# A change to a kernel

A Trainium2 kernel in raw Bass. Each change is traced through the code before it is run; then its result is given, and at the end why.

## The inputs

From the reference program:

~~~python
D_MODEL = 1024
BATCH = 1
SEQ = 512
DEPTH = 2
DEC_BATCH = 8
DEC_SEQ = 8
PAST_LEN = 2048
PAGE_SIZE = 128
N_MIXERS = 2
N_MLSTM = (DEPTH + 1) // 2
N_SWA = DEPTH // 2
MLSTM_HEADS = 4
MLSTM_DV = D_MODEL // MLSTM_HEADS
MLSTM_DK = MLSTM_DV // 2
MLSTM_CHUNK = 64
SWA_HEAD_DIM = 64
SWA_HEADS = D_MODEL // SWA_HEAD_DIM
SWA_KV_HEADS = 4
SWA_GROUP = SWA_HEADS // SWA_KV_HEADS
WINDOW = 128
ROT_DIM = SWA_HEAD_DIM // 4
ROPE_THETA = 500000.0
D_FF = 2816
CONV_W = 3
EPS = 1e-6
kernel_name = 'hybrid_mlstm_swa_convglu_step'
_drawn_inputs = setup_inputs
def setup_inputs(seed: int = 0) -> dict:
    key = jax.random.key(seed)
    ks = jax.random.split(key, 24)
    f32 = jnp.float32
    nrm = lambda k, shape, s: jax.random.normal(k, shape, f32) * s
    w_buf = min(WINDOW, PAST_LEN)
    mlstm_in_width = 2 * MLSTM_HEADS * MLSTM_DK + 2 * MLSTM_HEADS * MLSTM_DV + 2 * MLSTM_HEADS
    swa_in_width = (SWA_HEADS + 2 * SWA_KV_HEADS) * SWA_HEAD_DIM
    b_gates = jnp.concatenate([
        nrm(ks[0], (N_MLSTM, MLSTM_HEADS), 0.1),
        3.0 + nrm(ks[1], (N_MLSTM, MLSTM_HEADS), 0.1)], axis=-1)
    return {
        'x_prompt': nrm(ks[2], (BATCH, SEQ, D_MODEL), 1.0),
        'x_sample': nrm(ks[3], (DEC_BATCH, DEC_SEQ, D_MODEL), 1.0),
        'state_mlstm_C': nrm(ks[4], (N_MLSTM, DEC_BATCH, MLSTM_HEADS, MLSTM_DK, MLSTM_DV), 0.1),
        'state_mlstm_n': nrm(ks[5], (N_MLSTM, DEC_BATCH, MLSTM_HEADS, MLSTM_DK), 0.5),
        'state_mlstm_m': nrm(ks[6], (N_MLSTM, DEC_BATCH, MLSTM_HEADS), 1.0),
        'cache_swa_k': nrm(ks[7], (N_SWA, DEC_BATCH, w_buf, SWA_KV_HEADS, SWA_HEAD_DIM), 1.0),
        'cache_swa_v': nrm(ks[8], (N_SWA, DEC_BATCH, w_buf, SWA_KV_HEADS, SWA_HEAD_DIM), 1.0),
        'state_ffn_conv': nrm(ks[9], (DEPTH, DEC_BATCH, CONV_W - 1, D_FF), 1.0),
        'norm_mix': 1.0 + nrm(ks[10], (DEPTH, D_MODEL), 0.02),
        'norm_ffn': 1.0 + nrm(ks[11], (DEPTH, D_MODEL), 0.02),
        'w_mlstm_in': nrm(ks[12], (N_MLSTM, D_MODEL, mlstm_in_width), D_MODEL ** -0.5),
        'b_mlstm_gates': b_gates,
        'mlstm_head_norm': 1.0 + nrm(ks[13], (N_MLSTM, MLSTM_HEADS * MLSTM_DV), 0.02),
        'w_mlstm_out': nrm(ks[14], (N_MLSTM, MLSTM_HEADS * MLSTM_DV, D_MODEL), (MLSTM_HEADS * MLSTM_DV) ** -0.5),
        'w_swa_qkv': nrm(ks[15], (N_SWA, D_MODEL, swa_in_width), D_MODEL ** -0.5),
        'swa_q_norm': 1.0 + nrm(ks[16], (N_SWA, SWA_HEAD_DIM), 0.02),
        'swa_k_norm': 1.0 + nrm(ks[17], (N_SWA, SWA_HEAD_DIM), 0.02),
        'swa_sinks': nrm(ks[18], (N_SWA, SWA_HEADS), 0.5),
        'w_swa_out': nrm(ks[19], (N_SWA, SWA_HEADS * SWA_HEAD_DIM, D_MODEL), (SWA_HEADS * SWA_HEAD_DIM) ** -0.5),
        'w_ffn_up': nrm(ks[20], (DEPTH, D_MODEL, 2 * D_FF), D_MODEL ** -0.5),
        'ffn_conv_w': nrm(ks[21], (DEPTH, CONV_W, D_FF), CONV_W ** -0.5),
        'ffn_conv_b': nrm(ks[22], (DEPTH, D_FF), 0.02),
        'w_ffn_down': nrm(ks[23], (DEPTH, D_FF, D_MODEL), D_FF ** -0.5),
    }
def setup_inputs(seed=0):
    import zlib
    import numpy as np
    out = dict(_drawn_inputs(seed))
    spreads = {}
    factors = {'mlstm_head_norm': 4.544,
     'swa_q_norm': 8.0,
     'swa_k_norm': 2.834,
     'swa_sinks': 64.0,
     'ffn_conv_b': 4.068}
    for name, (base, spread) in spreads.items():
        noise = np.random.default_rng([zlib.crc32(name.encode()), seed]).standard_normal(out[name].shape)
        drawn = base * np.exp(spread * noise) if base else spread * noise
        out[name] = __import__('jax').numpy.asarray(drawn.astype(out[name].dtype))
    for name, factor in factors.items():
        out[name] = (out[name] * factor).astype(out[name].dtype)
    return out
~~~

## The kernel

This version passes the check below. Parts that the changes do not touch are left out, as marked.

~~~python
import concourse.bass as bass
from concourse import mybir
from contextlib import ExitStack
D = 1024
SEQ = 512
NB, TB = 8, 8
NS = NB * TB
T = SEQ + NS
HALF = T // 2
KD = D // 128
FF = 2816
KF = FF // 128
TT = 5
ROWS = [128, 128, 128, 128, NS]
MH, DK, DV = 4, 128, 256
# ... lines 16 to 19 left out
WSCALE = 64.0
NEG = -1.0e30
KEYS = WIN + NS
RING = 4
# ... lines 24 to 40 left out
COFF = {}
# ... lines 42 to 49 left out
def build(nc, I, O):
# ... lines 51 to 53 left out
    with ctx:
# ... lines 55 to 65 left out
        wH = sb("wH", [128, RING, 1024], f16)
        wL = sb("wL", [128, RING, 1024], f16)
# ... lines 68 to 71 left out
        sqsum, rstd = three[:, 0:T], three[:, TT * DV:]
# ... lines 73 to 78 left out
        ident, ones, eps = const("ident"), const("ones"), const("eps")
# ... lines 80 to 89 left out
        so = sb("so", [128, 4, T], into=ph)
# ... lines 91 to 107 left out
        GM = sb("GM", [4, T], into=early)
# ... lines 109 to 129 left out
        nnew = sb("nnew", [128, 36], into=ph)
        nrow = kts[0:36, 0:DK]
# ... lines 132 to 139 left out
        both = ExitStack()
# ... lines 141 to 179 left out
        PS = ctx.enter_context(nc.psum_tensor("PS", [128, 8, 512], f32))
        def pair(p):
            return PS[:, 2 * p:2 * p + 2, 0:HALF]
        def halves(ap):
            return ap.rearrange("p (a b) -> p a b", a=2)
# ... lines 185 to 188 left out
        hi_ready, lo_ready, unit_used = sem("hi_ready"), sem("lo_ready"), sem("unit_used")
# ... lines 190 to 194 left out
        chains = {"A": 0, "V": 0}
        def link(which, eng, ins):
            s = {"A": chA, "V": chV}[which]
            chains[which] += 1
            ins.then_inc(s, 1)
            eng.wait_ge(s, chains[which])
        nrm = {s: sem("norm_" + s) for s in ("ps", "rs", "tmp", "hi", "lo")}
        free = {s: sem(s + "_free") for s in ("qk", "v", "o", "qkv")}
# ... lines 203 to 209 stand in the diff
                                              "pt", "o", "os", "ob", "oh", "ol", "cz", "kz")}
        dKV = sem("dKV")
        ff = [{s: sem(f"ffn{i}_{s}") for s in ("hist", "gate", "tail", "acc", "half", "conv", "u",
                                               "gelu", "h32", "hH", "hL")} for i in range(2)]
        res = {s: (sem(s + "_res_x"), sem(s + "_res_sq")) for s in ("mout", "sout", "down0", "down1")}
# ... lines 215 to 221 left out
        def unit(name, i, u):
            n0 = SEG0[name]
            return n0 + 4 * i + u, u % RING, n0 // RING + i + u // RING
        def ahead(n):
            return n[0] + RING, n[1], n[2] + 1
        def split_act(act, n):
            num, slot, turn = n
            act.wait_ge(staged[slot], (turn + 1) * 16)
            if not (isinstance(num, int) and num < RING):
                act.wait_ge(unit_used, num - (RING - 1))
            nc.scalar.activation(wH[:, slot, :], stage[:, slot, :], ACT.Copy, scale=WSCALE).then_inc(hi_ready, 1)
        def split_dve(dve, n):
            num, slot, turn = n
            dve.wait_ge(hi_ready, num + 1)
            nc.vector.scalar_tensor_tensor(out=wL[:, slot, :], in0=stage[:, slot, :], scalar=WSCALE,
                                           in1=wH[:, slot, :], op0=ALU.mult,
                                           op1=ALU.subtract).then_inc(lo_ready, 1)
        THREE = [(0, 0), (0, 1), (1, 0)]
        def normed(b, k):
            return (hnH, hnL)[b][:, k, :]
        def gated(b, k):
            return (hmH, hmL)[b][:, k, :] if k < 6 else (hnH, hnL)[b][:, k, :]
# ... lines 244 to 247 left out
        def fm_unit(pe, n, ks, xs, out, first, last, k_wait=None, done=True, at=0):
            num, slot, _ = n
            pe.wait_ge(lo_ready, num + 1)
            w = (wH, wL)
            for j, k in enumerate(ks):
                if k_wait is not None:
                    k_wait(k)
                for a, b in THREE:
                    for hf in range(2):
# ... lines 257 to 260 left out
            if done:
                m.then_inc(unit_used, 1)
# ... lines 263 to 270 left out
        def tm_done(eng, name, c, tt):
            if tt < TT - 1:
                eng.wait_ge(tile_done[name], (TT - 1) * c + tt + 1)
            else:
                eng.wait_ge(unit_used, SEG0[name] + 4 * c + 4)
        SX = {"mout": 4, "sout": 4, "down0": 2, "down1": 2}
        def pe_norm(pe, i, name):
            pe.wait_ge(res[name][1], 2 + KD)
# ... lines 279 to 284 left out
        def act_rstd(act, i):
# ... lines 286 to 288 left out
            nc.scalar.activation(rstd[:, :], rstd[:, :], ACT.Exp, scale=-0.5).then_inc(nrm["rs"], 1)
        def residual(dve, name, m, p):
            nc.vector.scalar_tensor_tensor(out=halves(xT[:, m, :]), in0=pair(p), scalar=1.0 / WSCALE,
                                           in1=halves(xT[:, m, :]), op0=ALU.mult, op1=ALU.add).then_inc(res[name][0], 1)
        def act_tile(act, name, i, row, m, buf):
            act.wait_ge(res[name][0], m + 1 + SX[name])
            nc.scalar.activation(zH[:, m, :], xT[:, m, :], ACT.Copy, scale=pd[:, m, row:row + 1]).then_inc(nrm["hi"], 1)
            act.wait_ge(res[name][1], m + 1)
            nc.scalar.activation(ntmp[:, buf, :], xT[:, m, :], ACT.Square).then_inc(nrm["tmp"], 1)
        def dve_tile(dve, name, i, row, m, buf):
            dve.wait_ge(nrm["hi"], m + TILES(i) + 1)
            nc.vector.scalar_tensor_tensor(out=zL[:, m, :], in0=xT[:, m, :], scalar=pd[:, m, row:row + 1],
                                           in1=zH[:, m, :], op0=ALU.mult, op1=ALU.subtract).then_inc(nrm["lo"], 1)
            dve.wait_ge(nrm["tmp"], m + TILES(i) + 1)
            dve.wait_ge(res[name][1], m + 2)
            nc.vector.tensor_tensor(sqsum[:, :], sqsum[:, :], ntmp[:, buf, :], ALU.add).then_inc(res[name][1], 1)
        def dve_fm_res(dve, name, i, row, pairs=(0, 1, 2, 3)):
            link("V", dve, nc.vector.memset(sqsum[:, :], 0.0))
            with dve.Fori(0, 2) as it:
                for u in range(4):
                    n = unit(name, it, u)
                    dve.wait_ge(unit_used, n[0] + 1)
# ... lines 311 to 322 left out
        CONV_ROWS = NCO * KF // 4
        def pe_ffn(pe, L):
            up, down, f = f"up{L}", f"down{L}", ff[L]
            def up_two(i, first=False):
                for s in range(2):
                    pe.wait_ge(f["gate"], 2 * i + s + 1)
                    fm_unit(pe, unit(up, i, 2 * s), range(KD), scaled_x, pair(2 * s), True, True,
                            k_wait=(lambda k: pe.wait_ge(nrm["lo"], TILES(2 * L + 1) + k + 1)) if first and s == 0 else None)
# ... lines 331 to 338 left out
            pe.wait_ge(res[from_][0], SX[from_] + 5)
# ... lines 340 to 343 left out
            def two(i, name=down):
                for s in range(2):
                    pe.wait_ge(res[name][0], 2 * i + s + 1)
# ... lines 347 to 366 left out
            for m in range(KD - 1):
                pe.wait_ge(res[down][0], m + 1)
# ... lines 369 to 377 left out
            pe.wait_ge(res[down][0], KD)
            for hf in range(2):
                k0 = 0
                for u in range(4):
                    pe.wait_ge(lo_ready, SEG0[down] + 4 * (KD - 1) + u + 1)
# ... lines 383 to 396 left out
        def stripe(pe, m, tiles=range(TT)):
            pe.wait_ge(res["down1"][0], m + 1 + SX["down1"] + (tiles[0] > 0))
# ... lines 399 to 409 left out
        def act_stripe(act, m, a=0, b=4, n=0):
            act.wait_ge(ytr, m + 1 + n)
            nc.scalar.activation(ytok[:, a:b, 128 * m:128 * (m + 1)],
                                 PS[:, stripe_bank(m, n), 128 * a:128 * b].rearrange("p (a t) -> p a t", t=128),
                                 ACT.Copy).then_inc(yA, 1)
# ... lines 415 to 417 left out
        def act_ffn(act, L):
            up, down, f = f"up{L}", f"down{L}", ff[L]
            act.preload_act_table(ACT.Gelu)
            with act.Fori(0, KF // 2) as i:
                for s in range(2):
# ... lines 423 to 432 left out
                    nc.scalar.activation(hH[:, t, :], h32[:, s, :], ACT.Copy).then_inc(f["hH"], 1)
# ... lines 434 to 444 left out
            for lay in range(2):
                nc.scalar.activation(crow[:, lay, :], PS[0:CONV_ROWS, 4 + lay, :], ACT.Copy).then_inc(cin, 1)
# ... lines 447 to 454 left out
        def dve_ffn(dve, L):
# ... lines 456 to 461 left out
            with dve.Fori(0, KF // 2) as i:
                for s in range(2):
# ... lines 464 to 466 left out
                    dve.wait_ge(unit_used, ng[0] + 1)
# ... lines 468 to 484 left out
                    dve.wait_ge(unit_used, nu[0] + 1)
                    dve.wait_ge(f["hL"], t + 1)
                    nc.vector.scalar_tensor_tensor(out=halves(h32[:, s, :]), in0=pair(2 * s + 1), scalar=1.0 / WSCALE,
                                                   in1=halves(rstd[:, :]), op0=ALU.mult, op1=ALU.mult).then_inc(f["u"], 1)
# ... lines 489 to 498 left out
            def two(i):
                for s in range(2):
# ... lines 501 to 503 left out
                    dve.wait_ge(unit_used, SEG0[down] + 8 * i + 4 * s + 4)
# ... lines 505 to 511 left out
            for m in range(KD):
# ... lines 513 to 515 left out
                if m < KD - 1:
                    dve.wait_ge(unit_used, SEG0[down] + 4 * m + 4)
                    residual(dve, down, m, m % 2)
                else:
                    for hf in range(2):
                        dve.wait_ge(last_half, hf + 1)
                        x = xT[:, m, HALF * hf:HALF * (hf + 1)]
                        nc.vector.scalar_tensor_tensor(out=x, in0=pair(1)[:, hf, :], scalar=1.0 / WSCALE, in1=x,
                                                       op0=ALU.mult, op1=ALU.add).then_inc(res[down][0], 1)
# ... lines 525 to 611 left out
        MOUT_PAIR = (0, 3, 1, 2)
# ... lines 613 to 619 left out
        def _(pe):
# ... lines 621 to 634 left out
            def first_unit():
                pe.wait_ge(xA, 3)
                pe.wait_ge(lo_ready, 1)
                for hf in range(2):
                    pe.wait_ge(nrm["lo"], 3 + 2 * hf)
# ... lines 640 to 645 left out
                m.then_inc(unit_used, 1)
# ... lines 647 to 655 left out
            def token_factors():
                pe.wait_ge(par_in, 1)
                pe.wait_ge(x_diag, 1)
                for tt in range(TT):
                    lo, hi = 128 * tt, 128 * tt + ROWS[tt]
# ... lines 661 to 684 left out
            for j in range(3, 7):
                pe.wait_ge(free["qk"], j - 2)
# ... lines 687 to 689 left out
            pe.wait_ge(free["qk"], 7)
            def gate_columns():
# ... lines 692 to 701 left out
                nc.tensor.transpose(PS[:, 5, 64:96], n0r[:, :], ident[0:32, 0:32]).then_inc(gsem["tr"], 1)
                pe.wait_ge(free["qk"], 8)
# ... lines 704 to 711 left out
            for c in range(2):
                if c:
                    gate_columns()
                for u in range(4):
                    if c:
                        keys_turn(u)
                    num, slot, _ = unit("v", c, u)
                    pe.wait_ge(lo_ready, num + 1)
                    for tt in range(TT):
                        if u == 0:
                            pe.wait_ge(free["v"], TT * c + tt + 1)
# ... lines 723 to 729 left out
                        if tt == TT - 1:
                            m.then_inc(unit_used, 1)
# ... lines 732 to 734 left out
            def gate_tile(t):
                if t == 0:
                    pe.wait_ge(hsem["nraw"], 2)
                elif t % 2:
                    pe.wait_ge(free["o"], t)
                else:
                    pe.wait_ge(hsem["f"], t // 2)
                fm_unit(pe, unit("o", t // 4, t % 4), range(KD), normed, pair(2), True, True)
            def sample_weights():
                pe.wait_ge(free["v"], TT + 10)
                pe.wait_ge(gsem["kts"], 1)
                for h in range(MH):
                    nc.tensor.matmul(PS[0:NS, 3, NS * h:NS * (h + 1)], sel16[:, 128 * h:128 * h + NS],
                                     R16[:, SEQ:T], start=(h == 0), stop=False, skip_group_check=True)
                for h in range(MH):
                    nc.tensor.matmul(PS[0:NS, 3, NS * h:NS * (h + 1)], ident16[0:NS, 0:NS], bm16[:, :],
                                     start=False, stop=(h == MH - 1), skip_group_check=True)
                for h in range(MH):
                    m = nc.tensor.matmul(PS[0:NS, 3, 256 + NS * h:256 + NS * (h + 1)], kT[:, h, SEQ:T],
                                         qT[:, h, SEQ:T], start=False, stop=True, skip_group_check=True)
                m.then_inc(hsem["ss"], 1)
                for h in range(MH):
                    m = nc.tensor.matmul(PS[:, 4, NB * h:NB * (h + 1)], kts[:, 128 * h:128 * (h + 1)], wsm[:, h, :],
                                         start=(h == 0), stop=True, skip_group_check=True)
                m.then_inc(hsem["nraw"], 1)
            def head_scores(h):
                if h == 0:
                    pe.wait_ge(free["v"], TT + 8)
                    pe.wait_ge(gsem["parts"], 1)
                    pe.wait_ge(hsem["pad"], 1)
# ... lines 765 to 771 left out
                nc.tensor.matmul(PS[:, 0, :], sel, R16[:, 0:SEQ], start=True, stop=False)
                nc.tensor.matmul(PS[:, 0, :].rearrange("p (i t) -> p i t", i=4), ident16[:, :],
                                 cm16[:, :].unsqueeze(1).to_broadcast([128, 4, 128]), start=False,
                                 stop=True).then_inc(hsem["d"], 1)
                for i in range(4):
# ... lines 777 to 784 stand in the diff
                        pe.wait_ge(hsem["csi"], 2 * h)
                    nc.tensor.matmul(PS[:, 6 + i % 2, 0:DV + 1], kw[:, i, 128 * h:128 * (h + 1)], vM[:, i, h, :],
                                     start=True, stop=True).then_inc(hsem["u"], 1)
            def head_old_memories(h):
# ... lines 789 to 801 left out
            def head_values(h):
                hb = h % 2
                pe.wait_ge(hsem["w"], h + 1)
                pe.wait_ge(free["o"], 2 * h + 2)
# ... lines 806 to 818 left out
                m.then_inc(hsem["num"], 1)
# ... lines 820 to 831 left out
            def head_turn(h):
# ... lines 833 to 837 left out
                for e in range(2):
                    for tt in range(4):
                        nc.tensor.transpose(PS[:, long[e], 128 * tt:128 * (tt + 1)],
                                            ftok[:, tt, 128 * e:128 * (e + 1)], ident)
                    m = nc.tensor.transpose(PS[:, short, 128 * e:128 * (e + 1)], ftok[:, 4, 128 * e:128 * (e + 1)], ident)
                m.then_inc(hsem["t"], 1)
            head_scores(0)
            sample_weights()
# ... lines 846 to 853 stand in the diff
                head_old_memories(h)
                head_samples(h, 0)
                head_values(h)
                head_samples(h, 1)
            def mout_part(u, ks, k_wait=None):
                fm_unit(pe, unit("mout", 0, u), ks, gated, pair(MOUT_PAIR[u]), ks[0] == 0, ks[-1] == KD - 1,
                        k_wait=k_wait, done=(ks[-1] == KD - 1), at=ks[0])
            def gated_ready(k):
                pe.wait_ge(hsem["lo"], k + 1)
            pe.wait_ge(res["mout"][0], 2)
# ... lines 864 to 878 stand in the diff
            pe_ffn(pe, 0)
            def column_sums():
                pe.wait_ge(res["down0"][1], 2 + KD)
                for tt in range(TT):
# ... lines 883 to 885 left out
            def group(g):
# ... lines 887 to 891 left out
                if kind == "cache":
                    for q in range(4):
                        J, b = divmod(4 * args + q, NB)
                        m = nc.tensor.transpose(PS[:, group_bank(g), 128 * q:128 * (q + 1)],
                                                Kc[:, b, 128 * J:128 * (J + 1)], ident)
                elif kind == "q":
# ... lines 898 to 900 left out
                    for q in range(4):
                        m = nc.tensor.transpose(
                            PS[:, group_bank(g), 128 * q:128 * q + r],
                            qtok[0:r, tt, 512 * c + 128 * q:512 * c + 128 * (q + 1)],
                            ident[0:r, 0:r])
                else:
# ... lines 907 to 909 left out
                    for J in range(2):
                        m = nc.tensor.transpose(PS[:, group_bank(g), 128 * J:128 * J + r],
                                                qtok[0:r, tt, 1024 + 128 * J:1024 + 128 * (J + 1)],
                                                ident[0:r, 0:r])
                m.then_inc(asem["tr"], 1)
            for c in range(3):
                for u in range(4):
# ... lines 917 to 919 left out
                    num, slot, _ = unit("qkv", c, u)
                    pe.wait_ge(lo_ready, num + 1)
                    for tt in range(TT):
                        if u == 0:
                            pe.wait_ge(free["qkv"], TT * c + tt + 1)
                        if c == 0 and u == 0:
                            pe.wait_ge(res["down0"][0], SX["down0"] + (7 if tt < 2 else 8))
                        rows = ROWS[tt]
                        for kk in range(2):
                            if c == 0 and tt == 0:
                                pe.wait_ge(nrm["lo"], TILES(2) + 2 * u + kk + 1)
# ... lines 931 to 935 left out
                        if tt == TT - 1:
                            m.then_inc(unit_used, 1)
# ... lines 938 to 942 left out
            def scores(x):
# ... lines 944 to 946 left out
                else:
                    pe.wait_ge(free["qkv"], TT * 3 + 2 * x + 2)
                b0 = score_banks(x)
                if n >= 0:
                    pe.wait_ge(asem["trA"], 10 + n if J == 0 else 15 + n)
                    lo = 0 if n else 128
# ... lines 953 to 1039 left out
            def out_part(u, ks):
                pe.wait_ge(asem["e"], NI - 1 + u)
                pe.wait_ge(asem["ol"], NI - 4 if ks[0] < 4 else NI - 5 + ks[0])
# ... lines 1043 to 1090 left out
            for t in range(2, 8):
                pe.wait_ge(res["sout"][0], t + 1)
# ... lines 1093 to 1095 left out
        def _(act):
            act.sem_inc(free["qkv"], TT)
# ... lines 1098 to 1101 left out
            def x_high(tt):
                act.wait_ge(nrm["tmp"], tt + 1)
                nc.scalar.activation(x_tile(hnH, tt), x_tile(z32, tt), ACT.Copy).then_inc(nrm["hi"], 1)
                nc.scalar.activation(x_tile(xT, tt), x_turned(tt), ACT.Copy).then_inc(xA, 1)
# ... lines 1106 to 1114 left out
            link("A", act, m)
            link("A", act, nc.scalar.activation(xrs[:, :], xss[:, :], ACT.Ln, bias=eps, scale=1.0 / D))
# ... lines 1117 to 1119 left out
            nc.scalar.activation(gwH[:, :, :], gwS[:, :, :], ACT.Copy, scale=WSCALE).then_inc(gsem["w_hi"], 1)
# ... lines 1121 to 1123 left out
            nc.scalar.activation(halves(rstd[:, :]), pair(3), ACT.Copy).then_inc(nrm["rs"], 1)
            for j in range(3):
                split_act(act, ahead(unit("qk", j // 4, j % 4)))
            act.wait_ge(gsem["in"], 1)
            act.wait_ge(dMisc, 16 * 4)
            link("A", act, nc.scalar.activation(LI[:, :], LI[:, :], ACT.Identity, bias=gb[:, 0:1]))
            link("A", act, nc.scalar.activation(FG[:, :], FG[:, :], ACT.Identity, bias=gb[:, 1:2]))
            link("A", act, nc.scalar.activation(GL[:, :], FG[:, :], ACT.Abs))
            link("A", act, nc.scalar.activation(GL[:, :], GL[:, :], ACT.Exp, scale=-1.0))
            nc.scalar.activation(GL[:, :], GL[:, :], ACT.Ln, bias=ones[0:4, 0:1]).then_inc(gsem["softplus"], 1)
            for j in range(3, 8):
                split_act(act, ahead(unit("qk", j // 4, j % 4)))
# ... lines 1136 to 1141 left out
            for u in range(4):
                split_act(act, ahead(unit("v", 0, u)))
            act.wait_ge(gsem["cols"], 1)
            for j in range(4):
                act.wait_ge(gsem["kt"], j + 1)
                for h in range(MH):
                    m = nc.scalar.activation(kw[:, j, 128 * h:128 * (h + 1)], PS[:, 6 + j % 2, 128 * h:128 * (h + 1)],
                                             ACT.Copy, scale=gcol[:, j, 4 + h:5 + h])
                m.then_inc(gsem["kw"], 1)
                split_act(act, ahead(unit("v", 1, j)))
# ... lines 1152 to 1158 stand in the diff
                nc.scalar.activation(o, o, ACT.Exp, scale=-1.0).then_inc(hsem["so"], 1)
                split_act(act, ahead(unit("o", t // 4, t % 4)))
            def head_exps(h):
                hb = h % 2
                act.wait_ge(hsem["d"], h + 1)
                if h >= 2:
                    act.wait_ge(hsem["num"], h - 1)
# ... lines 1166 to 1169 left out
            def head_high(h):
                for e in range(2):
                    act.wait_ge(hsem["g"], 2 * h + e + 1)
                    nc.scalar.activation(gated(0, 2 * h + e), hs[:, e, :], ACT.Copy).then_inc(hsem["hi"], 1)
# ... lines 1174 to 1176 left out
            for h in range(MH):
# ... lines 1178 to 1188 left out
                act.wait_ge(hsem["num"], h + 1)
# ... lines 1190 to 1196 left out
                m.then_inc(hsem["sq"], 1)
                act.wait_ge(hsem["z"], h + 1)
                link("A", act, nc.scalar.activation(stat[:, 2, :], stat[:, 2, :], ACT.Ln))
                link("A", act, nc.scalar.activation(stat[:, 3, :], stat[:, 2, :], ACT.Exp, scale=-0.5))
                for tt in range(TT):
# ... lines 1202 to 1210 stand in the diff
            def column_rstd():
                act.wait_ge(nrm["ps"], 3)
                tall, short = rcol[:, 0:4], rcol[0:NS, 4:5]
                nc.scalar.activation(tall, PS[:, 5, 0:4], ACT.Ln, bias=eps, scale=1.0 / D)
                link("A", act, nc.scalar.activation(short, PS[0:NS, 5, 4:5], ACT.Ln, bias=eps[0:NS, :], scale=1.0 / D))
                nc.scalar.activation(tall, tall, ACT.Exp, scale=-0.5)
                link("A", act, nc.scalar.activation(short, short, ACT.Exp, scale=-0.5))
                nc.scalar.activation(tall, tall, ACT.Copy, scale=1.0 / WSCALE)
                nc.scalar.activation(short, short, ACT.Copy, scale=1.0 / WSCALE).then_inc(nrm["rs"], 1)
                act.wait_ge(nrm["rs"], 3)
            act.preload_act_table_set("natural_log_exp_and_others")
            def rms(c):
                act.wait_ge(asem["rss"], c + 1)
                r = rss[:, :, 0:8 if c else 4]
                link("A", act, nc.scalar.activation(r, r, ACT.Ln, bias=eps, scale=1.0 / HD))
                nc.scalar.activation(r, r, ACT.Exp, scale=-0.5).then_inc(asem["rs"], 1)
            act.wait_ge(asem["cz"], 2)
            for c in range(3):
                for u in range(3):
# ... lines 1230 to 1234 left out
                    split_act(act, ahead(unit("qkv", c, u)))
# ... lines 1236 to 1243 left out
                for tt in range(TT):
                    tm_done(act, "qkv", c, tt)
                    r = ROWS[tt]
                    for part in range(len(tm_parts(tt))):
# ... lines 1248 to 1252 left out
                        if c < 2:
                            m = nc.scalar.activation(dst, src, ACT.Copy, scale=rcol[0:r, tt:tt + 1])
                    m.then_inc(asem["sq"] if c == 2 else free["qkv"], 1)
                if c < 2:
                    split_act(act, ahead(unit("qkv", c, 3)))
            def exps(x):
# ... lines 1259 to 1262 left out
                for g in range(4):
                    if n >= 0:
                        lo = 0 if n else 128
# ... lines 1266 to 1271 left out
            def out_high(x):
# ... lines 1273 to 1277 left out
                nc.scalar.activation(cols(hnH), src, ACT.Copy).then_inc(asem["oh"], 1)
# ... lines 1279 to 1283 left out
            for x in range(NI):
# ... lines 1285 to 1294 left out
                if n == 0:
                    nc.scalar.activation(PT[:, x % 2, 1, :], PS[:, 5, :], ACT.Copy).then_inc(asem["pt"], 1)
                else:
                    nc.scalar.activation(PT[:, x % 2, :, :], PS[:, 4:6, :], ACT.Copy).then_inc(asem["pt"], 1)
# ... lines 1299 to 1307 left out
        def _(dve):
            dve.sem_inc(free["v"], TT)
            for s in ("mout", "sout"):
                dve.sem_inc(res[s][0], 4)
                dve.sem_inc(res[s][1], 2)
            for L in range(2):
                dve.sem_inc(res[f"down{L}"][0], 2)
                dve.sem_inc(res[f"down{L}"][1], 2)
# ... lines 1316 to 1329 left out
            def x_low(tt):
                dve.wait_ge(nrm["hi"], tt + 1)
                nc.vector.tensor_tensor(x_tile(hnL, tt), x_tile(z32, tt), x_tile(hnH, tt),
                                        ALU.subtract).then_inc(nrm["lo"], 1)
# ... lines 1334 to 1358 left out
            def qk_out(j):
                n = unit("qk", j // 4, j % 4)
                dve.wait_ge(unit_used, n[0] + 1)
                nc.vector.scalar_tensor_tensor(out=halves((qT, kT)[j // 4][:, j % 4, :]), in0=pair(QK_PAIR[j]),
                                               scalar=(1.0 / WSCALE, DK ** -0.5 / WSCALE)[j // 4], in1=halves(rstd[:, :]),
                                               op0=ALU.mult, op1=ALU.mult).then_inc(free["qk"], 1)
# ... lines 1365 to 1377 left out
            link("V", dve, nc.vector.scalar_tensor_tensor(out=GL[:, :], in0=FG[:, :], scalar=0.0, in1=GL[:, :],
                                                          op0=ALU.min, op1=ALU.subtract))
            dve.wait_ge(dMisc, 16 * 4)
            link("V", dve, nc.vector.tensor_tensor_scan(GB[:, :], scanm[:, 0:T], GL[:, :], 0.0,
                                                        ALU.mult, ALU.add))
            link("V", dve, nc.vector.tensor_tensor(LI[:, :], LI[:, :], GB[:, :], ALU.subtract))
            link("V", dve, nc.vector.tensor_copy(GA2[:, :], LI[:, :]))
# ... lines 1385 to 1388 left out
            link("V", dve, nc.vector.tensor_tensor(samples(GA2[:, SEQ:T])[:, :, 0:1], samples(LI[:, SEQ:T])[:, :, 0:1],
                                                   m0, ALU.max))
            link("V", dve, nc.vector.tensor_tensor_scan(GM[:, :], scanm[:, T:2 * T], GA2[:, :], 0.0,
                                                        ALU.add, ALU.max))
            nc.vector.tensor_tensor(GB[:, :], GB[:, :], GM[:, :], ALU.add)
            nc.vector.tensor_scalar(R[:, 0:T], GM[:, :], -1.0, None, ALU.mult)
            chunks = GM[:, 0:SEQ].rearrange("p (i t) -> p i t", t=128)
# ... lines 1396 to 1416 left out
            link("V", dve, nc.vector.tensor_copy(R16[0:4, :], R[:, :]))
            link("V", dve, nc.vector.tensor_tensor(R[:, :], R[:, :], R16[0:4, :], ALU.subtract))
            link("V", dve, nc.vector.tensor_copy(Rm[:, :], R[:, :]))
            nc.vector.tensor_copy(R16[32:36, :], Rm[:, :])
            nc.vector.tensor_tensor(R16[64:68, :], R[:, :], Rm[:, :], ALU.subtract).then_inc(gsem["parts"], 1)
            for c in range(2):
                if c:
# ... lines 1424 to 1437 left out
                    nc.vector.memset(nqP[:, :, :], 0.0).then_inc(hsem["pad"], 1)
                for u in range(3):
                    split_dve(dve, ahead(unit("v", c, u)))
                for tt in range(TT):
                    tm_done(dve, "v", c, tt)
                    dst = vM[0:ROWS[tt], tt, 2 * c:2 * c + 2, 0:DV]
                    if tt < TT - 1:
                        m = nc.vector.tensor_scalar(dst, PS[:, tt, :].rearrange("p (h e) -> p h e", h=2),
                                                    xrs[:, tt:tt + 1], 1.0 / WSCALE, ALU.mult, ALU.mult)
                    else:
                        for j, (part, _) in enumerate(tm_parts(tt)):
                            m = nc.vector.tensor_scalar(dst[:, j, :], part, xrs[0:NS, tt:tt + 1], 1.0 / WSCALE,
                                                        ALU.mult, ALU.mult)
                    m.then_inc(free["v"], 1)
                split_dve(dve, ahead(unit("v", c, 3)))
# ... lines 1453 to 1456 left out
            def head_queries(h):
# ... lines 1458 to 1460 left out
                if h >= 2:
                    dve.wait_ge(hsem["num"], h - 1)
# ... lines 1463 to 1466 left out
                link("V", dve, m)
# ... lines 1468 to 1473 left out
                nc.vector.tensor_tensor(qr[:, hb, :], qT[:, h, 128:SEQ], PS[:, 1, 0:SEQ - 128],
                                        ALU.mult).then_inc(hsem["q"], 1)
            def head_weights(h):
                hb = h % 2
# ... lines 1478 to 1486 stand in the diff
                                                by_group(PS[0:NS, 3, 256 + NS * h:256 + NS * (h + 1)]), ALU.mult)
                m.then_inc(hsem["ws"], 1)
            def head_keys(h):
                if h:
                    dve.wait_ge(hsem["cs"], 2 * h)
# ... lines 1492 to 1503 stand in the diff
                        continue
                    dve.wait_ge(hsem["c"], 4 * h + i)
                    nc.vector.scalar_tensor_tensor(out=Cst[:, hb, i, :], in0=Cst[:, hb, i - 1, :],
                                                   scalar=dec[:, hb, i - 1:i], in1=PS[:, 6 + i % 2, 0:DV + 1],
                                                   op0=ALU.mult, op1=ALU.add).then_inc(hsem["c"], 1)
# ... lines 1509 to 1517 stand in the diff
                    dve.wait_ge(hsem["f"], h)
                nc.vector.tensor_copy(stat[:, 1, :], PS[:, 3, DV:DV + TT]).then_inc(hsem["nq"], 1)
                dve.wait_ge(hsem["nq"], h + 1)
                link("V", dve, nc.vector.scalar_tensor_tensor(out=stat[:, 1, :], in0=stat[:, 1, :], scalar=EPS,
                                                              in1=stat[:, 1, :], op0=ALU.mult, op1=ALU.mult))
                link("V", dve, nc.vector.scalar_tensor_tensor(out=stat[:, 1, :], in0=e1c[:, :, h], scalar=EPS,
                                                              in1=stat[:, 1, :], op0=ALU.mult, op1=ALU.max))
            def head_stats(h):
                dve.wait_ge(hsem["sq"], h + 1)
                nc.vector.scalar_tensor_tensor(out=stat[:, 2, :], in0=stat[:, 0, :], scalar=1.0 / DV,
                                               in1=stat[:, 1, :], op0=ALU.mult, op1=ALU.add).then_inc(hsem["z"], 1)
            def head_new_memories(h, rnd):
                hb = h % 2
                dve.wait_ge(hsem["cs"], 2 * h + rnd + 1)
                if rnd == 0:
                    n0h = n0T[:, :].rearrange("p (b h) -> p b h", h=MH)[:, :, h]
                    nc.vector.tensor_copy(nnew[:, h:h + 1], Cst[:, hb, 3, DV:DV + 1])
                    link("V", dve, nc.vector.tensor_tensor(nmul[:, :], n0h, dec[:, hb, 3:3 + NB], ALU.mult))
                    nc.vector.tensor_tensor(nnew[:, 4:36].rearrange("p (b h) -> p b h", h=MH)[:, :, h], nmul[:, :],
# ... lines 1537 to 1544 left out
            def head_gate(h):
                dve.wait_ge(hsem["t"], h + 1)
                dve.wait_ge(hsem["so"], 2 * h + 2)
                if h:
                    dve.wait_ge(hsem["lo"], 2 * h)
                long, short = turn_banks(h)
                for e in range(2):
                    nw, o = pd[:, 2 * h + e, 4:5], so[:, (2 * h + e) % 4, :]
# ... lines 1553 to 1559 left out
            def head_low(h):
                for e in range(2):
                    dve.wait_ge(hsem["hi"], 2 * h + e + 1)
                    nc.vector.tensor_tensor(gated(1, 2 * h + e), hs[:, e, :], gated(0, 2 * h + e),
                                            ALU.subtract).then_inc(hsem["lo"], 1)
            dve.wait_ge(gsem["kts"], 1)
# ... lines 1566 to 1577 stand in the diff
                if h:
                    head_low(h - 1)
                gate_input(2 * h + 1)
                head_new_memories(h, 0)
                split_dve(dve, ahead(unit("o", h // 2, 2 * (h % 2) + 1)))
# ... lines 1583 to 1587 left out
            dve.wait_ge(hsem["lo"], 2 * MH)
            dve_fm_res(dve, "mout", 1, 2, MOUT_PAIR)
            dve_ffn(dve, 0)
            def norm_rope(c):
# ... lines 1592 to 1596 left out
                dve.wait_ge(free["qkv"], TT * (c + 2))
# ... lines 1598 to 1610 left out
                link("V", dve, nc_.tensor_tensor(x4, x4, rss[:, :, 0:nh].unsqueeze(3).to_broadcast([128, TT, nh, HD]),
                                                 ALU.mult))
                yield
                if c == 0:
# ... lines 1615 to 1617 left out
                    link("V", dve, m)
                    yield
                lo, hi = x4[:, :, :, 0:8], x4[:, :, :, 8:16]
                turned = [rt[:, q, :, 0:8 * nh].rearrange("p t (h d) -> p t h d", d=8) for q in range(4)]
                for q, (u, name) in enumerate(((lo, "cos"), (hi, "sin"), (hi, "cos"), (lo, "sin"))):
# ... lines 1623 to 1639 left out
            for c in range(3):
# ... lines 1641 to 1647 left out
                if c == 2:
                    for tt in range(TT):
                        dve.wait_ge(asem["sq"], tt + 1)
                        for part in range(len(tm_parts(tt))):
                            src, dst, _ = qkv_part(c, tt, part)
                            m = nc.vector.tensor_scalar(dst, src, rcol[0:ROWS[tt], tt:tt + 1], None, ALU.mult)
                        m.then_inc(free["qkv"], 1)
# ... lines 1655 to 1658 left out
            def maxima(x):
# ... lines 1660 to 1665 left out
                if n >= 0:
                    lo = 0 if n else 128
# ... lines 1668 to 1673 left out
                link("V", dve, nc.vector.tensor_reduce(four(s[:, 0, :]), src, AX.X, ALU.max))
                link("V", dve, nc.vector.scalar_tensor_tensor(out=four(s[:, 2, :]), in0=four(s[:, 0, :]),
                                                              scalar=-HD ** -0.5, in1=nsink, op0=ALU.mult, op1=ALU.min))
                nc.vector.tensor_tensor(four(s[:, 3, :]), sink, four(s[:, 2, :]), ALU.add).then_inc(asem["m"], 1)
            def normalise(x):
# ... lines 1679 to 1681 left out
                link("V", dve, nc.vector.tensor_tensor(s[:, 4, :], s[:, 4, :], s[:, 5, :], ALU.add))
                link("V", dve, nc.vector.reciprocal(s[:, 1, :], s[:, 4, :]))
                if not late(x):
                    lo = 0 if n else 128
# ... lines 1686 to 1721 left out
        def _(sp):
            def load(n, src, cols=1024):
                num, slot, _turn = n
                if not (isinstance(num, int) and num < RING):
                    sp.wait_ge(lo_ready, num - (RING - 1))
                sp.dma_start(stage[:, slot, 0:cols].rearrange("p (k c) -> p k c", k=src.shape[1]), src) \
                    .then_inc(staged[slot], 16)
# ... lines 1729 to 1795 left out
        def _(pool):
# ... lines 1797 to 1817 left out
            pool.wait_ge(lo_ready, 4)
            pool.wait_ge(nrm["lo"], TT)
# ... lines 1820 to 1834 left out
            pool.wait_ge(hsem["nin"], 1)
# ... lines 1836 to 1843 left out
            pool.wait_ge(unit_used, SEG0["qkv"])
# ... lines 1845 to 1870 left out
            for L in range(2):
                prompt = O["prompt_conv"][L, 0].rearrange("r (t c) -> (r t) c", c=128)
                sample = O["sample_conv"][L].rearrange("b r (t c) -> (b r t) c", c=128)
                for g in range(4):
                    lo, hi = CONV_ROWS * g, CONV_ROWS * (g + 1)
                    if g == 0:
                        store(prompt, crow[0:2 * KF, L, 0:128])
                        lo = 2 * KF
                    store(sample[lo - 2 * KF:hi - 2 * KF, :], crow[lo - CONV_ROWS * g:CONV_ROWS, L, 128 * g:128 * (g + 1)])
            pool.wait_ge(out_done, 16 * outs[0])
def constants():
    import numpy as np
    c = np.zeros((128, NCONST), np.float32)
    def put(name, a, rows=128):
        lo, hi = COFF[name]
# ... lines 1886 to 1935 left out
    I = {n: nc.dram_tensor("in_" + n, a.shape, f32, kind="ExternalInput").ap() for n, a in arrays.items()}
# ... lines 1937 to 1940 left out
~~~

## The check

Each version is built for the chip and then run in the instruction-level simulator with its race detector on. The run must end, and the outputs must be finite and agree with the reference within bounds. A version can fail by a data race, a semaphore race, a deadlock, NaN or inf, wrong values, a read of memory that it has not written, or a refusal by the build. The simulator fills memory that was never written with NaN and refuses most reads of bytes that still belong to an earlier tile.

## Change 1, to the kernel above

~~~diff
--- before.py
+++ after.py
@@ -203,7 +203,7 @@
         tile_done = {s: sem(s + "_tile_done") for s in ("v", "qkv")}
         gsem = {s: sem("gate_" + s) for s in ("w_hi", "w_lo", "ps", "in", "softplus", "scans", "rows", "tr", "cols", "m_out", "kt", "kw", "kts", "exps", "parts")}
         hsem = {s: sem("head_" + s) for s in ("r", "d", "s", "ss", "es", "ws", "nraw", "nq", "q", "e", "w", "kwm", "u", "c", "num", "cs", "csi",
-                                              "sq", "z", "f", "t", "g", "hi", "lo", "pad", "ntr", "nin", "so")}
+                                              "sq", "z", "f", "t", "g", "hi", "lo", "sat", "pad", "nin", "so")}
         dC0 = [sem("dC0a"), sem("dC0b")]
         c_out = [sem("c_outa"), sem("c_outb")]
         asem = {s: sem("attn_" + s) for s in ("sq", "rss", "rs", "rope", "tr", "trA", "trV", "s", "m", "e", "p", "t",
@@ -777,8 +777,8 @@
                     m = nc.tensor.matmul(PS[:, 2, 128 * i:128 * (i + 1)], kT[:, h, 128 * i:128 * (i + 1)],
                                          qT[:, h, 128 * i:128 * (i + 1)], start=True, stop=True)
                 m.then_inc(hsem["s"], 1)
-            def head_states(h):
-                for i in range(4):
+            def head_states(h, chunks):
+                for i in chunks:
                     if i >= 2:
                         pe.wait_ge(hsem["c"], 4 * h + i - 1)
                     elif h:
@@ -846,8 +846,9 @@
             for h in range(MH):
                 if h:
                     head_scores(h)
-                head_states(h)
+                head_states(h, (0, 1))
                 gate_tile(2 * h)
+                head_states(h, (2, 3))
                 if h:
                     head_turn(h - 1)
                 gate_tile(2 * h + 1)
@@ -864,15 +865,28 @@
             mout_part(0, range(6), gated_ready)
             pe.wait_ge(hsem["csi"], 2 * MH)
             mout_part(1, range(6))
-            nc.tensor.transpose(PS[0:36, 2, 0:DK], nnew[:, :], ident).then_inc(hsem["ntr"], 1)
+            pe.wait_ge(hsem["f"], MH)
+            nc.tensor.transpose(PS[0:36, 3, 2 * DK:3 * DK], nnew[:, :], ident)
             head_turn(MH - 1)
+            def mout_half(hf, ks):
+                num, slot, _ = unit("mout", 0, 2)
+                pe.wait_ge(lo_ready, num + 1)
+                for k in ks:
+                    for a, b in THREE:
+                        m = nc.tensor.matmul(pair(MOUT_PAIR[2])[:, hf, :], (wH, wL)[a][:, slot, 128 * k:128 * (k + 1)],
+                                             gated(b, k)[:, HALF * hf:HALF * (hf + 1)],
+                                             start=(k == 0 and (a, b) == THREE[0]),
+                                             stop=(k == KD - 1 and (a, b) == THREE[2]))
+                return m
+            mout_half(0, range(6))
             mout_part(0, range(6, KD), gated_ready)
             mout_part(1, range(6, KD))
+            pe.wait_ge(res["mout"][0], 4)
+            mout_half(0, range(6, KD))
             pe.wait_ge(hsem["g"], 2 * MH)
             pe.wait_ge(hsem["nin"], 1)
-            pe.wait_ge(res["mout"][0], 4)
-            for u in (2, 3):
-                mout_part(u, range(KD))
+            mout_half(1, range(KD)).then_inc(unit_used, 1)
+            mout_part(3, range(KD))
             for u in range(4):
                 pe.wait_ge(res["mout"][0], 4 + u + 1)
                 fm_unit(pe, unit("mout", 1, u), range(KD), gated, pair(MOUT_PAIR[u]), True, True)
@@ -1152,7 +1166,7 @@
             act.wait_ge(gsem["kt"], TT)
             nc.scalar.activation(kts[:, :], PS[0:NS, 6, :], ACT.Copy).then_inc(gsem["kts"], 1)
             def gate_sigmoid(t):
-                act.wait_ge(free["o"], t + 1)
+                act.wait_ge(hsem["sat"], t + 1)
                 o = so[:, t % 4, :]
                 link("A", act, nc.scalar.activation(o, o, ACT.Exp))
                 link("A", act, nc.scalar.activation(o, o, ACT.Ln, bias=ones[:, 0:1]))
@@ -1202,9 +1216,8 @@
                     m = nc.scalar.activation(ftok[:, tt, :], num_of(tt), ACT.Copy,
                                              scale=stat[:, 3, (tt + 1) % TT:(tt + 1) % TT + 1])
                 m.then_inc(hsem["f"], 1)
-            act.wait_ge(hsem["ntr"], 1)
-            nc.scalar.activation(nrow[:, :], PS[0:36, 2, 0:DK], ACT.Copy).then_inc(hsem["nin"], 1)
             head_high(MH - 1)
+            nc.scalar.activation(nrow[:, :], PS[0:36, 3, 2 * DK:3 * DK], ACT.Copy).then_inc(hsem["nin"], 1)
             act_fm_res(act, "mout", 1, 2)
             act_rstd(act, 1)
             act_ffn(act, 0)
@@ -1478,9 +1491,10 @@
                 dve.wait_ge(hsem["e"], h + 1)
                 dve.wait_ge(hsem["s"], h + 1)
                 nc.vector.tensor_tensor(w4[:, hb, :], w4[:, hb, :], PS[:, 2, :], ALU.mult).then_inc(hsem["w"], 1)
-            def sample_weights():
+            def sample_vectors():
                 dve.wait_ge(hsem["nraw"], 1)
                 nc.vector.tensor_copy(nraw[:, :], PS[:, 4, 0:MH * NB]).then_inc(hsem["nraw"], 1)
+            def sample_weights():
                 dve.wait_ge(hsem["es"], 1)
                 for h in range(MH):
                     m = nc.vector.tensor_tensor(spread(wsP[:, h, :]), by_group(ws64[:, h, :]),
@@ -1492,12 +1506,12 @@
                 nc.vector.tensor_tensor(kwm[:, :, :], kts[:, 128 * h:128 * (h + 1)].unsqueeze(1).to_broadcast([NS, NB, DK]),
                                         wsm[:, h, :].unsqueeze(2).to_broadcast([NS, NB, DK]), ALU.mult) \
                     .then_inc(hsem["kwm"], 1)
-            def head_states(h):
+            def head_states(h, chunks):
                 hb = h % 2
                 dve.wait_ge(hsem["q"], h + 1)
                 if h >= 2:
                     dve.wait_ge(c_out[hb], 32 * (h // 2))
-                for i in range(4):
+                for i in chunks:
                     dve.wait_ge(hsem["u"], 4 * h + i + 1)
                     if i == 0:
                         nc.vector.tensor_copy(Cst[:, hb, 0, :], PS[:, 6, 0:DV + 1]).then_inc(hsem["c"], 1)
@@ -1509,9 +1523,10 @@
             def gate_input(t):
                 dve.wait_ge(unit_used, SEG0["o"] + t + 1)
                 o = so[:, t % 4, :]
-                link("V", dve, nc.vector.scalar_tensor_tensor(out=halves(o), in0=pair(2), scalar=-1.0 / WSCALE,
-                                                              in1=halves(rstd[:, :]), op0=ALU.mult, op1=ALU.mult))
-                nc.vector.tensor_scalar(o, o, 88.0, None, ALU.min).then_inc(free["o"], 1)
+                nc.vector.scalar_tensor_tensor(out=halves(o), in0=pair(2), scalar=-1.0 / WSCALE,
+                                               in1=halves(rstd[:, :]), op0=ALU.mult, op1=ALU.mult).then_inc(free["o"], 1)
+                dve.wait_ge(free["o"], t + 1)
+                nc.vector.tensor_scalar(o, o, 88.0, None, ALU.min).then_inc(hsem["sat"], 1)
             def head_normaliser(h):
                 dve.wait_ge(hsem["num"], h + 1)
                 if h:
@@ -1566,12 +1581,15 @@
             dve.wait_ge(hsem["pad"], 1)
             for h in range(MH):
                 head_queries(h)
-                head_states(h)
+                if h == 0:
+                    sample_vectors()
+                head_states(h, (0, 1))
                 head_weights(h)
                 if h == 0:
                     sample_weights()
                 head_keys(h)
                 gate_input(2 * h)
+                head_states(h, (2, 3))
                 if h:
                     head_gate(h - 1)
                 split_dve(dve, ahead(unit("o", h // 2, 2 * (h % 2))))
~~~

### Trace

1. The hunks in order.
   - Semaphores: `ntr` goes, `sat` comes, so the count is equal.
   - PE `head_states(h, chunks)`: banks 6 and 7, semaphores `c`, `csi`, `u`.
   - PE head loop: chunks 0,1, then `gate_tile(2 * h)` (banks 4,5), then chunks 2,3.
   - PE tail: the `nnew` transpose moves from bank 2 to bank 3, columns 256:384, after `f` >= 4. Unit 2 of mout (pair 1, banks 2,3) is split by half.
   - ACT `gate_sigmoid` waits on `sat`.
   - ACT `nrow` copy moves behind `head_high(MH - 1)` and reads bank 3.
   - DVE: `sample_vectors` is split off, `head_states` takes chunks, and `gate_input` increments `free["o"]` after its first instruction and `sat` after its second.
   - DVE head loop: the order changes to match PE.

2. Can the PE chunks 2,3 stall? Chunk 2 waits `c` >= 4h+1 and chunk 3 waits `c` >= 4h+2. DVE `head_states(h, (0, 1))` raises `c` to 4h+2 before it meets `gate_input`. For h=0 the values are 1 and 2, for h=3 they are 13 and 14. DVE chunk i waits `u` >= 4h+i+1. For h=0, i=2, `u` >= 3 comes from PE after `gate_tile(0)`, and DVE needs `unit_used` from that same tile one call earlier. The two engines visit the stages in the same order. The accumulation at i=2 waits `c` >= 4h+2, at i=3 `c` >= 4h+3, so each DVE read of the previous `Cst` slice is fenced. The second `c_out` wait repeats a satisfied value.

3. Does `gate_tile(0)` deadlock on `hsem["nraw"]` >= 2? PE raises it to 1 in `sample_weights()`, before the loop. DVE raises it to 2 in `sample_vectors`, now before its chunks 0,1. With the copy left in its old place, DVE would wait only on `u`, `e`, `s` first, so neither placement cycles. The copy reads bank 4, and the tile writes banks 4,5 only after `nraw` >= 2. The `es` wait stays in DVE `sample_weights`, before `gate_input(0)` as before.

4. Is `free["o"]` too early for a consumer? PE uses it for banks 4,5: odd t waits `free["o"]` >= t, and `head_values` waits 2h+2. The gate tile in those banks is read only by the first instruction of `gate_input`, which carries the increment. ACT needs the clamped `so` and now waits `sat` >= t+1. The clamp reads what the previous DVE instruction wrote. The Trainium skill (VectorE: DVE Perf Modes) says the DRAIN does not make this safe and a semaphore does; `dve.wait_ge(free["o"], t + 1)` is that semaphore. `free["o"]` has no printed initial credit: t=0 gives 1, t=1 gives 2, t=7 gives 8. Dropping the `link` lowers both the increments and the Python count of `chains["V"]`, so later links agree.

5. The reorder moves `w`, `ws`, `kwm` and `free["o"]` for tile 2h ahead of DVE's reads of bank 6 (chunk 2) and bank 7 (chunk 3). Does anything rely on the old order? `head_samples(h, 0)` writes banks that `csi` guards; `elif h: pe.wait_ge(hsem["csi"], 2 * h)` and the wait before `mout_part(1, ...)` put them at 6,7. It needs DVE's chunk 3 read of bank 7 to be finished, which means `c` >= 4h+4. Before the change a wait on `kwm` >= h+1 would have supplied that; now it would not. The waits of `head_old_memories` and `head_samples` are left out, so whether `c` >= 4h+4 is awaited cannot be settled. The printed lines neither close this nor show a failure. `head_values` waits `free["o"]` >= 2h+2, raised after chunk 3, but it comes after the first samples call.

6. `head_turn(h - 1)` still follows all four PE chunks, and DVE `head_gate(h - 1)` follows its chunks. PE reaches the turn needing only `c` >= 4h+2, already past. No cycle.

7. Tail, transpose into bank 3. Who read bank 3 last? DVE's `nq` copy of columns 256:261 precedes `z`, ACT waits `z` before the scaling that ends in `f`, and PE now waits `f` >= MH. Head 2's turn is consumed by `head_gate(2)`. `mout_part(0, range(6), gated_ready)` waits `lo` up to 6, which follows it. `nnew` is covered by the same `csi` >= 8 wait that stood before the old transpose.

8. Does `head_turn(MH - 1)` overwrite columns 256:384 of bank 3? `turn_banks` is left out. Banks 0,1 and 6,7 hold open mout sums. The old code let ACT read bank 2 with only `ntr` between, while PE ran on into the turn, so bank 2 was not a turn bank there. That leaves 3, 4, 5 for two long and one short. A short bank gets columns 0:64 and 128:192, disjoint from 256:384; a long one would overwrite. The chosen columns fit short = 3, though that line is hidden. These transposes accumulate nothing, so cleared written-bits do no harm here.

9. Is the ACT read of bank 3 ordered? The transpose has no increment, but `t` is on a later PE matmul, and the Trainium skill (TensorE: Matmul & The Clock Gate) states that MATMULs complete in program order. DVE waits `t` >= 4, raises `g` to 8 and has then finished its reads of the turn banks. ACT `head_high(3)` waits `g` >= 7 and 8, then copies. So ACT and DVE do not meet in bank 3. PE meanwhile writes bank 2 and banks 0,1,6,7. PE touches bank 3 only after `g` >= 8 and `nin` >= 1, so there is no PSUM collision of the kind the Trainium skill (PSUM — Partial Sum Buffer) describes.

10. `mout_half(0, range(6))` into bank 2: `head_weights(3)` signals `w`, which `head_values(3)` awaited; its last reader, `head_gate(2)`, comes before `lo` reaches 6, which PE awaited; number reads are covered by `f`. Operands k=0..5 are `hmH/hmL`, ready through `lo` >= 6. Chunks 6,7 follow `mout_part(0, range(6, KD), gated_ready)`, hence `lo` >= 8. Weights: `lo_ready` for mout unit 2 comes from the split after `gate_input(6)` in head 3, independent of the tail.

11. Accumulation: half 0 starts once at k=0, (0,0), resumes at k=6 without start, and stops at k=7, (1,0). Half 1 is bank 3 with its own start. Output is 288 fp32 columns, inside one bank. Weight columns 128k:128k+128 for k=0..7 fill the 1024. A start in bank 3 clears only bank 3's bits. `unit_used` rises once per unit in order 0,1,2,3: the half-0 calls add nothing and half 1 adds one. Half 1 ends last, so the residual's read of pair 1 and reuse of the slot are safe.

12. Cycle check for `nin`: ACT needs `g`, which needs `t`, raised before any wait on `nin`. DVE `head_low(3)` needs `hi` from `head_high(3)`, before the copy. PE's `lo` >= 8 needs no `nin`. No cycle. `nrow` aliases `kts`; its write comes later than before, so older readers stay ahead.

13. Weighing: no certain fault. The riskiest access is `head_samples(h, 0)` writing bank 7 against DVE chunk 3, whose deciding wait is unseen; failure there would be a data race. Second is the turn bank layout. The newly written bank 3 traffic is closed by `pe.wait_ge(hsem["g"], 2 * MH)` and `pe.wait_ge(hsem["nin"], 1)`. The split signals of `gate_input` are complete. The forecast is a pass, with a data race as the main alternative.

Verdict before the run: it passes the check (chance of passing: 71 in 100).

### Result

The version passed the check.

## Why change 1 passed

A near version failed with a data race:

~~~text
PsumBankConflict: PSUM bank conflict (core 0): PE WRITE(PS) and the earlier Activation READ(PS) both use PSUM bank 3, partitions 0-31, and nothing orders them: the earlier instruction is Activation instruction #171 and engine PE is only synchronized with Activation instructions through #159.
Prior Instruction I-6665 : ACT Activation out=[dt.float32@three_set+1024:[[1856, 128], [1, 256]]] in=[dt.float32@PS_set+1536:[[4096, 128], [1, 256]], 0, dt.float32@stat_set+15:[[20, 128], [1, 1]], 0] func=ActivationFunctionType.Copy  update:S[head_f]++1
[cut]
~~~

From that version to this one:

~~~diff
--- before.py
+++ after.py
@@ -866,4 +866,5 @@
             pe.wait_ge(hsem["csi"], 2 * MH)
             mout_part(1, range(6))
+            pe.wait_ge(hsem["f"], MH)
             nc.tensor.transpose(PS[0:36, 3, 2 * DK:3 * DK], nnew[:, :], ident)
             head_turn(MH - 1)
~~~

The easiest place to break was the move of the `nnew` transpose from bank 2 to bank 3, columns 256:384. For head 3, ACT still scales its numerators there. The near version's message shows `in=[dt.float32@PS_set+1536:...[1, 256]]`, which is bank 3, columns 0:256, with update `S[head_f]++1`.

The columns are disjoint, yet the message counts by bank and partitions. The Trainium skill (PSUM — Partial Sum Buffer) gives the same rule: two engines in one bank × quadrant collide even at disjoint columns. That rule decides the case.

Only `pe.wait_ge(hsem["f"], MH)` differs. `f` rises once per head, so 4 means that head 3's last scaling has completed before the transpose. Without the line, the printed PE waits guarantee only `f` >= 3, from `gate_tile(6)`, and the message says PE was synchronized through Activation #159 while the read was #171. The message does not name the PE instruction; the transpose is likely, as the first printed bank 3 write after head 3's numerators. In the kernel before the change this transpose went to bank 2.

ACT's later read of the transposed rows is ordered by `t`, `g` and `head_high`, and PE's next printed write to bank 3 waits `nin` >= 1.

On a chip. No chip run of this version is shown, and a pass in the simulator leaves that open.

The trace in hindsight. The forecast was right. Step 7 decided it with "PE now waits `f` >= MH", but step 13 left that line out of its closing reasons.

Step 3: "only on `u`, `e`, `s`": DVE's `head_states` also waits `q` and `c`.
Step 6: "needing only `c` >= 4h+2": PE also waits `csi` >= 2h, `f` >= h and `lo_ready`.
Step 7: "Who read bank 3 last? DVE's `nq` copy": ACT's scaling reads it later, as the message shows.
Step 8: "0:64 and 128:192": the short transposes fill 0:256, still clear of 256:384.

Step 8 guessed `turn_banks`. Steps 5, 7, 9 and 10 leaned partly on left-out lines. The pass settles, for the simulator, the `head_samples` and turn bank doubts.

To carry over. When a PE output moves to another PSUM bank, find the last read or write of that bank by every other engine, at any column, and check that PE's waits cover its completion.
